# A change to a kernel

A Trainium2 kernel in Tile. Each change is traced through the code before it is run; then its result is given, and at the end why.

## The inputs

From the reference program:

~~~python
D_MODEL = 1024
BATCH = 1
SEQ = 256
DEPTH = 2
DEC_BATCH = 1
DEC_SEQ = 256
PAST_LEN = 128
GRID_W = 64
N_EVEN = (DEPTH + 1) // 2
N_ODD = DEPTH // 2
NA_HEADS = 8
NA_HEAD_DIM = 64
NA_WIDTH = NA_HEADS * NA_HEAD_DIM
NA_WIN_R = 8
NA_WIN_C = 16
SGU_WIDTH = 512
SGU_GROUPS = 4
SGU_GROUP_DIM = SGU_WIDTH // SGU_GROUPS
SGU_CHUNK = 128
MLA_HEADS = 8
MLA_Q_LORA = 256
MLA_KV_LORA = 128
MLA_NOPE = 64
MLA_ROPE = 32
MLA_V = 64
MLA_WIDTH = MLA_HEADS * MLA_V
MLA_Q_BLOCK = 128
ROPE_THETA = 10000.0
CONV_WIDTH = 512
CONV_K = 31
D_FF = 2816
FFN_CONV_K = 3
LN_EPS = 1e-5
RMS_EPS = 1e-6
ALPHA = (2 * DEPTH) ** 0.25
BETA = (8 * DEPTH) ** -0.25
EVEN_IN = 3 * NA_WIDTH + 2 * SGU_WIDTH
EVEN_MIX = NA_WIDTH + SGU_WIDTH
ODD_IN = MLA_Q_LORA + MLA_KV_LORA + MLA_ROPE + 2 * CONV_WIDTH
ODD_MIX = MLA_WIDTH + CONV_WIDTH
kernel_name = 'hybrid_natten_sgu_mla_conformer_encoder'
~~~

The reference program's inputs, by name, type and shape:

~~~text
x_prompt: float32 [1, 256, 1024]
x_sample: float32 [1, 256, 1024]
w_in_even: float32 [1, 1024, 2560]
rpb: float32 [1, 8, 15, 31]
sgu_ln_g: float32 [1, 512]
sgu_ln_b: float32 [1, 512]
sgu_w: float32 [1, 4, 128, 128]
sgu_b: float32 [1, 4, 128]
w_out_even: float32 [1, 1024, 1024]
w_in_odd: float32 [1, 1024, 1440]
q_norm_g: float32 [1, 256]
w_uq: float32 [1, 256, 768]
kv_norm_g: float32 [1, 128]
w_ukv: float32 [1, 128, 1024]
conv_w: float32 [1, 31, 512]
conv_b: float32 [1, 512]
conv_ln_g: float32 [1, 512]
conv_ln_b: float32 [1, 512]
w_out_odd: float32 [1, 1024, 1024]
ffn_w_up: float32 [2, 1024, 5632]
ffn_conv_w: float32 [2, 3, 5632]
ffn_conv_b: float32 [2, 5632]
ffn_w_down: float32 [2, 2816, 1024]
ln1_g: float32 [2, 1024]
ln1_b: float32 [2, 1024]
ln2_g: float32 [2, 1024]
ln2_b: float32 [2, 1024]
~~~

## The kernel

This version passes the check below. Parts that the changes do not touch are left out, as marked.

~~~python
from contextlib import ExitStack
import concourse.bass as bass
import concourse.tile as tile
from concourse import mybir
from concourse.masks import make_identity
# ... lines 6 to 11 stand in the diff
P = 128
D = 1024
KC = 8
S = 256
T = 512
NT = 4
ALPHA = 4.0 ** 0.25
# ... lines 19 to 24 stand in the diff
                  ("fw0", 44 * 4), ("fw1", 44 * 4), ("qg", 2), ("kvg", 1),
                  ("cw", 4 * 32), ("clg", 4), ("clb", 4)):
    PCOL[_name] = (_n, _w)
    _n += _w
NPAR = _n
class Ctx:
    pass
def bcast_rows(ap, offset, n):
    return bass.AP(ap.tensor, offset, [[0, P], [1, n]])
@with_exitstack
def tile_encoder(ctx: ExitStack, tc: tile.TileContext, I, O):
    nc = tc.nc
    const = ctx.enter_context(tc.tile_pool(name="const", bufs=1))
    rawp = ctx.enter_context(tc.tile_pool(name="rawp", bufs=4))
    wp = ctx.enter_context(tc.tile_pool(name="wp", bufs=12))
    actp = ctx.enter_context(tc.tile_pool(name="actp", bufs=30))
# ... lines 41 to 47 stand in the diff
        return f"{s}_{cnt[0]}"
    def act(shape, dt=F32, s="a"):
        return actp.tile(shape, dt, tag="act", name=nm(s))
    def tmp(shape, dt=F32, s="t"):
# ... lines 52 to 61 stand in the diff
        hi = wp.tile([P, 1024], F32R, tag="w", name=nm("whi"))
        nc.scalar.copy(out=hi[:, :n], in_=raw[:, :n])
        lo = wp.tile([P, 1024], F32R, tag="w", name=nm("wlo"))
        nc.vector.tensor_tensor(out=lo[:, :n], in0=raw[:, :n], in1=hi[:, :n].bitcast(F32), op=ALU.subtract)
        return hi, lo
    def split(dst, src, sl=slice(0, 512)):
        nc.scalar.copy(out=dst[:, 0, sl], in_=src)
        nc.vector.tensor_tensor(out=dst[:, 1, sl], in0=src, in1=dst[:, 0, sl].bitcast(F32), op=ALU.subtract)
    ident = const.tile([P, P], F32, name="ident")
    make_identity(nc, ident)
    par = const.tile([P, NPAR], F32, name="par")
    nc.scalar.dma_start(out=par, in_=I["par"])
    epsc = const.tile([P, 3], F32, name="epsc")
    nc.vector.memset(epsc[:, 0:1], LN_EPS)
    nc.vector.memset(epsc[:, 1:2], RMS_EPS)
    nc.vector.memset(epsc[:, 2:3], -0.5)
    def pc(name, i):
        o, _ = PCOL[name]
        return par[:, o + i:o + i + 1]
    def gemm_feat(ps, hi, lo, xT, seqs=(0, 1), n=KC):
        if len(seqs) == 2:
            tsl = slice(0, T)
        else:
            tsl = slice(seqs[0] * S, seqs[0] * S + S)
        for k in range(n):
            xh, xl = xT[k][:, 0, tsl], xT[k][:, 1, tsl]
            wh, wl = hi[:, k * P:(k + 1) * P], lo[:, k * P:(k + 1) * P]
            mm(ps[:, tsl], wh, xh, k == 0, False)
            mm(ps[:, tsl], wh, xl, False, False)
            mm(ps[:, tsl], wl, xh, False, k == n - 1)
    def gemm_tok(pss, xk, t, hi, lo, slices, first, last):
        xh, xl = xk[:, 0, t * P:(t + 1) * P], xk[:, 1, t * P:(t + 1) * P]
        for ps, sl in zip(pss, slices):
            n = sl.stop - sl.start
            mm(ps[:, :n], xh, hi[:, sl], first, False)
            mm(ps[:, :n], xh, lo[:, sl], False, False)
        for ps, sl in zip(pss, slices):
            n = sl.stop - sl.start
            mm(ps[:, :n], xl, hi[:, sl], False, last)
    def rstd_of(var, eps):
        r = small(2, "rstd")
        nc.vector.tensor_scalar(out=r[:, 0:1], in0=var, scalar1=eps, scalar2=None, op0=ALU.add)
        nc.gpsimd.tensor_tensor(out=r[:, 1:2], in0=r[:, 0:1], in1=epsc[:, 2:3], op=ALU.pow)
        return r[:, 1:2]
    def stats(srcs):
        st = sp.tile([P, 2, 6], F32, tag="st", bufs=4, name=nm("st"))
        for i, s_ in enumerate(srcs):
            nc.vector.bn_stats(out=st[:, i, :], in_=s_)
        mv = small(2, "mv")
        nc.vector.bn_aggr(out=mv, in_=st[:, :len(srcs), :])
        return mv[:, 0:1], rstd_of(mv[:, 1:2], LN_EPS)
    def normalize(out, src, mu, rstd):
        nc.vector.tensor_scalar(out=out, in0=src, scalar1=mu, scalar2=rstd, op0=ALU.subtract, op1=ALU.mult)
    xscr = [nc.dram_tensor(f"xscr{i}", (NT, P, D), F32, kind="Internal").ap() for i in range(3)]
# ... lines 116 to 146 stand in the diff
        banks = {}
        for t in range(NT):
# ... lines 149 to 155 stand in the diff
            if q == 1:
                sl = slice(s * S, s * S + S)
                for k in range(KC):
                    if s == 0:
                        xT.append(act([P, 2, T], F32R, "xT"))
                    src = banks[k // 2][:, (k % 2) * S:(k % 2) * S + S]
# ... lines 162 to 214 stand in the diff
            x = act([P, 2, T], F32R, "xT")
            split(x, xr[:, :T])
            xT.append(x)
            hi, lo = wload(I["wug"][k], 1024)
            for c in range(4):
                sl = slice(c * P, (c + 1) * P)
                mm(psu[c], hi[:, sl], x[:, 0, :], k == 0, False)
                mm(psu[c], hi[:, sl], x[:, 1, :], False, False)
                mm(psu[c], lo[:, sl], x[:, 0, :], False, k == KC - 1)
            for t in range(NT):
                gemm_tok([psg[t]], x, t, hi, lo, [slice(512, 1024)], k == 0, k == KC - 1)
        sgr = act([P, 1024], s="sgr")
        nc.gpsimd.dma_start(out=sgr, in_=bcast_rows(I["sgu_rows"], 0, 1024))
        sgb = act([P, 1024], s="sgb")
        nc.gpsimd.dma_start(out=sgb[:, :512], in_=bcast_rows(I["sgu_rows"], 1024, 512))
        nc.gpsimd.dma_start(out=sgb[:, 512:], in_=I["sgu_wT"])
        uT, vt = [], []
        for i in range(2):
            uT.append(act([P, 2, 512], s="uT"))
            vt.append(act([P, 2, 512], s="vt"))
        for c in range(4):
            nc.scalar.activation(out=uT[c // 2][:, c % 2, :], in_=psu[c], func=AF.Gelu_apprx_tanh)
        for t in range(NT):
            v = vt[t // 2][:, t % 2, :]
            nc.scalar.activation(out=v, in_=psg[t], func=AF.Gelu_apprx_tanh)
            mu, rstd = stats([v])
# ... lines 241 to 259 stand in the diff
                for rr in range(2):
                    rq = 2 * qt + rr
                    nc.gpsimd.dma_start(out=bias[rr * 64:rr * 64 + 64, :, qt].rearrange("p h r c -> p h (r c)"),
                                        in_=I["rpb"][:, 2 * p:2 * p + 2, 3 - rq:7 - rq, :].rearrange(
# ... lines 264 to 286 stand in the diff
            m = tmp([P, 512], s="sgm")
            nc.vector.tensor_tensor(out=m.rearrange("p (n q) -> p n q", n=4),
                                    in0=ps.rearrange("p (n q) -> p n q", n=4),
                                    in1=sgb[:, None, g * P:(g + 1) * P].broadcast_to([P, 4, P]), op=ALU.add)
# ... lines 291 to 357 stand in the diff
            for kk in range(2):
# ... lines 359 to 364 stand in the diff
            a = tmp([P, nh, 32], s="ra")
            b = tmp([P, nh, 32], s="rb")
            nc.vector.tensor_tensor(out=a, in0=src, in1=rope[:, q, 0:1, :].broadcast_to([P, nh, 32]), op=ALU.mult)
            nc.vector.tensor_tensor(out=b[:, :, 0:16], in0=src[:, :, 16:32],
                                    in1=rope[:, q, 1:2, 0:16].broadcast_to([P, nh, 16]), op=ALU.mult)
            nc.vector.tensor_tensor(out=b[:, :, 16:32], in0=src[:, :, 0:16],
# ... lines 371 to 468 stand in the diff
        last_up = None
        banks = {}
        order = [[(0, 1)], ] + [[(j,)] for j in range(2, NPAIR)]
        loaded = {}
        def conv(ps, ch):
            c = tmp([P, 2, S], s="cv")
            pv = ps.rearrange("p (s t) -> p s t", s=2)
            nc.scalar.activation(out=c, in_=pv, func=AF.Identity, scale=pc(fw, ch * 4 + 1), bias=pc(fw, ch * 4 + 3))
            nc.vector.scalar_tensor_tensor(out=c[:, :, 1:S], in0=pv[:, :, 0:S - 1], scalar=pc(fw, ch * 4),
                                           in1=c[:, :, 1:S], op0=ALU.mult, op1=ALU.add)
            nc.vector.scalar_tensor_tensor(out=c[:, :, 0:S - 1], in0=pv[:, :, 1:S], scalar=pc(fw, ch * 4 + 2),
                                           in1=c[:, :, 0:S - 1], op0=ALU.mult, op1=ALU.add)
            return c
        def evac(j, psg, psv):
            cg = conv(psg, 2 * j)
            cv = conv(psv, 2 * j + 1)
            nc.scalar.activation(out=cg, in_=cg, func=AF.Silu)
            nc.vector.tensor_tensor(out=cg, in0=cg, in1=cv, op=ALU.mult)
            g = act([P, 2, T], F32R, "gT")
            split(g, cg.rearrange("p s t -> p (s t)"))
            gT.append(g)
        def load(j):
            out = []
            for v in range(2):
                hi, lo = wload(wu[:, j, v].rearrange("p k n -> p (k n)"), 1024)
                out.append((bank(pA, "up"), hi, lo))
            return out
        head = [load(0), load(1)]
        for s in range(2):
            for hd in head:
                for ps, hi, lo in hd:
# ... lines 500 to 512 stand in the diff
                gemm_tok([psB[t]], gT[k], t, *w0[k], halves[1:], k == 0, False)
        psA = [bank(pA, "dn0") for _ in range(NT)]
        for k in range(2):
            for t in range(NT):
                gemm_tok([psA[t]], gT[k], t, *w0[k], halves[:1], k == 0, False)
        NL = 4
        after = None
        for k in range(2, NPAIR - NL):
            w = wload(wd[k], 1024)
# ... lines 522 to 528 stand in the diff
            for i in range(NL):
                gemm_tok([psA[t], psB[t]], gT[NPAIR - NL + i], t, *w[i], halves, False, i == NL - 1)
# ... lines 531 to 549 stand in the diff
        nc.vector.tensor_tensor(out=res.x[t], in0=res.x[t], in1=res.rows[1], op=ALU.add)
        nc.sync.dma_start(out=O["y"][t], in_=res.x[t])
def layout(inp):
    import numpy as np
    f = {k: np.asarray(v) for k, v in inp.items()}
    a = {}
    x = np.concatenate([f["x_prompt"][0], f["x_sample"][0]], axis=0)
    a["x"] = x.reshape(NT, P, D)
    a["xT"] = x.T.reshape(KC, P, T)
    wi = f["w_in_even"][0]
    a["wug"] = wi[:, 1536:2560].reshape(KC, P, 1024)
    a["wv"] = wi[:, 1024:1536].reshape(KC, P, 512).transpose(1, 0, 2)
    a["wqk"] = wi[:, :1024].reshape(KC, P, 2, 4, P).transpose(1, 3, 2, 0, 4).reshape(P, 8, KC, P)
    for i, n in enumerate(("w_out_even", "w_out_odd")):
        a[f"wout{i}"] = f[n][0].reshape(KC, P, 2, 512).transpose(1, 2, 0, 3)
    for l in range(2):
        a[f"wup{l}"] = f["ffn_w_up"][l].reshape(KC, P, 2, NPAIR, P).transpose(1, 3, 2, 0, 4)
        a[f"wdn{l}"] = f["ffn_w_down"][l].reshape(NPAIR, P, D)
    wo = f["w_in_odd"][0]
    a["wglu"] = wo[:, 416:].reshape(KC, P, 2, 4, P).transpose(1, 3, 2, 0, 4)
    a["wc"] = wo[:, :416].reshape(KC, P, 416).transpose(1, 0, 2)
    a["wuq"] = f["w_uq"][0].reshape(2, P, 768).transpose(1, 0, 2)
    a["wukv"] = f["w_ukv"][0].reshape(P, 8, 2, 64).transpose(0, 2, 1, 3).reshape(P, 1024)
    def cols(v):
        return v.reshape(-1, P).T
    par = []
    for n in ("ln1_g0", "ln1_b0", "ln2_g0", "ln2_b0", "ln1_g1", "ln1_b1"):
        par.append(cols(f[n[:-1]][int(n[-1])]))
    for l in range(2):
        w = np.concatenate([f["ffn_conv_w"][l], f["ffn_conv_b"][l][None]], axis=0)
        w = w.reshape(4, 2, NPAIR, P).transpose(3, 2, 1, 0)
        par.append(w.reshape(P, -1))
    par.append(cols(f["q_norm_g"][0]))
    par.append(cols(f["kv_norm_g"][0]))
    w = np.concatenate([f["conv_w"][0], f["conv_b"][0][None]], axis=0)
    par.append(w.reshape(32, 4, P).transpose(2, 1, 0).reshape(P, -1))
    par.append(cols(f["conv_ln_g"][0]))
    par.append(cols(f["conv_ln_b"][0]))
    a["par"] = np.concatenate(par, axis=1)
    a["rows"] = np.stack([f["ln1_g"][0], f["ln1_b"][0], f["ln2_g"][0], f["ln2_b"][0],
                          f["ln1_g"][1], f["ln1_b"][1], f["ln2_g"][1], f["ln2_b"][1]])
    a["sgu_rows"] = np.concatenate([f["sgu_ln_g"][0], f["sgu_ln_b"][0], f["sgu_b"][0].reshape(-1)])[None]
    a["sgu_wT"] = f["sgu_w"][0].transpose(2, 0, 1).reshape(P, 512)
    rp = np.pad(f["rpb"][0][:, 4:11], ((0, 0), (0, 0), (48, 48)), mode="edge")
    win = np.lib.stride_tricks.sliding_window_view(rp, 64, axis=2)
    a["rpb"] = win[:, :, ::-1, :].transpose(2, 0, 1, 3)
    c = np.arange(64)
    c0 = np.clip(c - 8, 0, 48)
    ok = (c[None, :] >= c0[:, None]) & (c[None, :] < c0[:, None] + 16)
    m = np.where(ok, np.float32(0), np.float32(-1e30)).astype(np.float32)
    a["mask"] = np.concatenate([m, m], axis=0)
    pos = np.arange(S, dtype=np.float32)
# ... lines 602 to 604 left out
    r = np.stack([np.concatenate([co, co], 1), np.concatenate([-si, si], 1)], axis=1)
    a["rope"] = r.reshape(2, P, 2, 32).transpose(1, 0, 2, 3).astype(np.float32)
    return {k: np.ascontiguousarray(v) for k, v in a.items()}
def kernel(**inputs):
# ... lines 609 to 613 left out
    I = {k: nc.dram_tensor("in_" + k, v.shape, mybir.dt.from_np(v.dtype), kind="ExternalInput").ap()
         for k, v in arrays.items()}
    O = {"y": nc.dram_tensor("out_y", (NT, P, D), F32, kind="ExternalOutput").ap()}
    with tile.TileContext(nc) as tc:
        tile_encoder(tc, I, O)
    r = run_bass_kernel_spmd(nc, [{"in_" + k: v for k, v in arrays.items()}], core_ids=[0])
    y = np.asarray(r.results[0]["out_y"]).reshape(2, 1, S, D)
    return y[0], y[1]
~~~

## The check

Each version is built for the chip and then run in the instruction-level simulator with its race detector on. The run must end, and the outputs must be finite and agree with the reference within bounds. A version can fail by a data race, a semaphore race, a deadlock, NaN or inf, wrong values, a read of memory that it has not written, or a refusal by the build. The simulator fills memory that was never written with NaN and refuses most reads of bytes that still belong to an earlier tile. Tile gives a tile its slot at its first write; tiles of one tag take their slots in the order in which the code first writes them, while other ready work may be reordered; a deadlock over slots is found when the kernel is built. The race detector takes semaphore waits and drains, with what follows from them, as order. Queue order serves between TensorE's matmuls and transposes, except in the row-tile case below; on another engine it does not order a compute instruction's write after an earlier compute instruction's read, whatever the distance. It also counts as data races, when nothing orders them, two engines on one PSUM bank and 32-partition quadrant, reads included; two matmuls from different row tiles of one tiling mode into one bank and quadrant; and two Pool instructions in which different Q7 cores both read or both write the same 16 partitions, the cores being counted from each operand's start partition. A wait on an engine's compute instruction covers its earlier compute instructions. Most reads of SBUF or PSUM bytes last written under another tensor's name are refused, padding included.

## Change 1, to the kernel above

~~~diff
--- before.py
+++ after.py
@@ -6,6 +6,7 @@
 from concourse._compat import with_exitstack
 F32 = mybir.dt.float32
 F32R = mybir.dt.float32r
+BF16 = mybir.dt.bfloat16
 AF = mybir.ActivationFunctionType
 ALU = mybir.AluOpType
 AX = mybir.AxisListType
@@ -19,6 +20,7 @@
 LN_EPS = 1e-5
 RMS_EPS = 1e-6
 NPAIR = 22
+NPOOL = 12
 PCOL = {}
 _n = 0
 for _name, _w in (("ln1_g0", 8), ("ln1_b0", 8), ("ln2_g0", 8), ("ln2_b0", 8), ("ln1_g1", 8), ("ln1_b1", 8),
@@ -41,7 +43,8 @@
     tp = ctx.enter_context(tc.tile_pool(name="tp", bufs=8))
     sp = ctx.enter_context(tc.tile_pool(name="sp", bufs=24))
     pA = ctx.enter_context(tc.tile_pool(name="pA", bufs=4, space=bass.MemoryType.PSUM))
-    pB = ctx.enter_context(tc.tile_pool(name="pB", bufs=4, space=bass.MemoryType.PSUM))
+    pB = ctx.enter_context(tc.tile_pool(name="pB", bufs=2, space=bass.MemoryType.PSUM))
+    pC = ctx.enter_context(tc.tile_pool(name="pC", bufs=2, space=bass.MemoryType.PSUM))
     cnt = [0]
     def nm(s):
         cnt[0] += 1
@@ -52,10 +55,23 @@
         return tp.tile(shape, dt, tag="tmp", name=nm(s))
     def small(w, s="s"):
         return sp.tile([P, w], F32, tag="small", name=nm(s))
+    class Ring:
+        def __init__(self, n, s):
+            self.t = [act([P, 2, 512], s=s) for _ in range(n)]
+            self.i = 0
+        def get(self):
+            j = self.i % (2 * len(self.t))
+            self.i += 1
+            return self.t[j // 2][:, j % 2, :].rearrange("p (a k) -> p a k", a=2)
     def bank(pool, s="ps"):
         return pool.tile([P, 512], F32, tag="b", name=nm(s))
+    last_mm = [None]
     def mm(out, lhsT, rhs, first, last):
-        nc.tensor.matmul(out=out, lhsT=lhsT, rhs=rhs, start=first, stop=last)
+        last_mm[0] = nc.tensor.matmul(out=out, lhsT=lhsT, rhs=rhs, start=first, stop=last)
+    def after_mm(ins, m):
+        tc.add_manual_dep(ins.ins, m.ins.name,
+                          mybir.DependencyInfo(mybir.DependencyClass.Sync, mybir.DependencyReason.DATA),
+                          reason="paced")
     def wload(src, n):
         raw = rawp.tile([P, 1024], F32, tag="raw", name=nm("raw"))
         nc.sync.dma_start(out=raw[:, :n], in_=src)
@@ -116,31 +132,35 @@
     class Res:
         def __init__(self, src, gi, after):
             self.x = []
+            self.sm = [small(4, "sm") for _ in range(NT)]
             self.rows = act([P, 1024], s="rowg"), act([P, 1024], s="rowb")
-            self.r = [None] * NT
             for t in range(NT):
                 x = act([P, 1024], s="xres")
-                ins = nc.gpsimd.dma_start(out=x, in_=src[t])
-                self.dep(ins, after)
+                after_mm(nc.gpsimd.dma_start(out=x, in_=src[t]), after)
                 self.x.append(x)
             for row, j in zip(self.rows, (0, 1)):
-                ins = nc.gpsimd.dma_start(out=row, in_=bcast_rows(I["rows"], (2 * gi + j) * D, D))
-                self.dep(ins, after)
-        def dep(self, ins, after):
-            if after is not None:
-                tc.add_manual_dep(ins.ins, after.ins.name,
-                                  mybir.DependencyInfo(mybir.DependencyClass.Sync, mybir.DependencyReason.DATA),
-                                  reason="late residual")
+                after_mm(nc.gpsimd.dma_start(out=row, in_=bcast_rows(I["rows"], (2 * gi + j) * D, D)), after)
         def add(self, t, ps, half):
             sl = slice(half * 512, half * 512 + 512)
             nc.vector.scalar_tensor_tensor(out=self.x[t][:, sl], in0=self.x[t][:, sl], scalar=ALPHA, in1=ps,
-                                           op0=ALU.mult, op1=ALU.add)
+                                           op0=ALU.mult, op1=ALU.add, accum_out=self.sm[t][:, half:half + 1])
+        def stat(self, t):
+            sm, x = self.sm[t], self.x[t]
+            nc.vector.tensor_scalar(out=sm[:, 2:3], in0=sm[:, 0:1], scalar1=sm[:, 1:2], scalar2=-1.0 / D,
+                                    op0=ALU.add, op1=ALU.mult)
+            junk = tmp([P, 1024], BF16, s="junk")
+            nc.scalar.activation(out=junk, in_=x, func=AF.Square, bias=sm[:, 2:3], accum_out=sm[:, 3:4])
+            v = small(2, "v")
+            nc.vector.tensor_scalar(out=v[:, 0:1], in0=sm[:, 3:4], scalar1=1.0 / D, scalar2=LN_EPS,
+                                    op0=ALU.mult, op1=ALU.add)
+            nc.gpsimd.tensor_tensor(out=v[:, 1:2], in0=v[:, 0:1], in1=epsc[:, 2:3], op=ALU.pow)
+            return sm[:, 2:3], v[:, 1:2]
         def norm(self, t):
             x = self.x[t]
-            mu, rstd = stats([x[:, 0:512], x[:, 512:1024]])
-            normalize(x, x, mu, rstd)
-        def affine(self, t):
-            nc.gpsimd.tensor_tensor(out=self.x[t], in0=self.x[t], in1=self.rows[0], op=ALU.mult)
+            nmu, rstd = self.stat(t)
+            nc.vector.tensor_scalar(out=x, in0=x, scalar1=nmu, scalar2=rstd, op0=ALU.add, op1=ALU.mult)
+        def affine(self, t, after):
+            after_mm(nc.gpsimd.tensor_tensor(out=self.x[t], in0=self.x[t], in1=self.rows[0], op=ALU.mult), after)
             nc.gpsimd.tensor_tensor(out=self.x[t], in0=self.x[t], in1=self.rows[1], op=ALU.add)
     def ln_to_feat(res, gname, bname, scr):
         xT = []
@@ -149,7 +169,7 @@
             s, q = divmod(t, 2)
             res.norm(t)
             if q == 0:
-                banks = [bank(pB, "lnT") for _ in range(4)]
+                banks = [bank(pB if i < 2 else pC, "lnT") for i in range(4)]
             for k in range(KC):
                 nc.tensor.transpose(banks[k // 2][:, (k % 2) * S + q * P:(k % 2) * S + q * P + P],
                                     res.x[t][:, k * P:(k + 1) * P], ident)
@@ -162,53 +182,49 @@
                     g, b = pc(gname, k), pc(bname, k)
                     xv = tmp([P, S], s="xv")
                     nc.scalar.activation(out=xv, in_=src, func=AF.Identity, scale=g, bias=b)
-                    nc.vector.tensor_copy(out=xT[k][:, 0, sl], in_=xv)
+                    nc.scalar.activation(out=xT[k][:, 0, sl], in_=src, func=AF.Identity, scale=g, bias=b)
                     nc.vector.tensor_tensor(out=xT[k][:, 1, sl], in0=xv, in1=xT[k][:, 0, sl].bitcast(F32),
                                             op=ALU.subtract)
-        for t in range(NT):
-            res.affine(t)
-            nc.gpsimd.dma_start(out=scr[t], in_=res.x[t])
-        return xT
-    def out_proj(wname, mixT, groups, src, gi, after, late=()):
-        res = Res(src, gi, after)
-        W = I[wname]
-        full = [slice(0, 512)]
-        def load(half, g):
+        def spill():
+            for t in range(NT):
+                res.affine(t, last_mm[0])
+                nc.gpsimd.dma_start(out=scr[t], in_=res.x[t])
+        return xT, spill
+    class OutProj:
+        def __init__(self, wname, mixT, g0, g1):
+            self.W, self.mixT, self.g = I[wname], mixT, (g0, g1)
+            self.ps = [None, None]
+        def load(self, half, g):
             out = {}
             for j in range(0, 4, 2):
-                hi, lo = wload(W[:, half, g[j]:g[j] + 2, :].rearrange("p k n -> p (k n)"), 1024)
+                hi, lo = wload(self.W[:, half, g[j]:g[j] + 2, :].rearrange("p k n -> p (k n)"), 1024)
                 for jj in range(2):
                     out[g[j] + jj] = (hi[:, jj * 512:(jj + 1) * 512], lo[:, jj * 512:(jj + 1) * 512])
             return out
-        g0, g1 = groups
-        ps0 = [bank(pA, "op0") for _ in range(NT)]
-        w = load(0, g0)
-        for k in g0:
-            for t in range(NT):
-                gemm_tok([ps0[t]], mixT[k], t, w[k][0], w[k][1], full, k == g0[0], False)
-        for f in late:
-            f()
-        ps1 = [bank(pB, "op1") for _ in range(NT)]
-        w = load(1, g0)
-        for k in g0:
-            for t in range(NT):
-                gemm_tok([ps1[t]], mixT[k], t, w[k][0], w[k][1], full, k == g0[0], False)
-        w = load(0, g1)
-        for k in g1:
-            for t in range(NT):
-                gemm_tok([ps0[t]], mixT[k], t, w[k][0], w[k][1], full, False, k == g1[-1])
-        for t in range(NT):
-            res.add(t, ps0[t], 0)
-        w = load(1, g1)
-        for t in range(NT):
-            for k in g1:
-                gemm_tok([ps1[t]], mixT[k], t, w[k][0], w[k][1], full, False, k == g1[-1])
-            res.add(t, ps1[t], 1)
-        return res
+        def step(self, k, t, half, w):
+            gemm_tok([self.ps[half][t]], self.mixT[k], t, w[k][0], w[k][1], [slice(0, 512)],
+                     k == self.g[0][0], k == self.g[1][-1])
+        def first(self, half):
+            self.ps[half] = [bank(pA, "op0") for _ in range(NT)] if half == 0 else dn_banks()
+            w = self.load(half, self.g[0])
+            for k in self.g[0]:
+                for t in range(NT):
+                    self.step(k, t, half, w)
+        def second(self, src, gi):
+            res = Res(src, gi, last_mm[0])
+            w = [self.load(h, self.g[1]) for h in range(2)]
+            for t in range(NT):
+                for h in range(2):
+                    for k in self.g[1]:
+                        self.step(k, t, h, w[h])
+                    res.add(t, self.ps[h][t], h)
+            return res
+    def dn_banks():
+        return [bank(pB if t < 2 else pC, "dn1") for t in range(NT)]
     def even_mixer():
         xT = []
         psu = [bank(pA, "u") for _ in range(4)]
-        psg = [bank(pB, "g") for _ in range(4)]
+        psg = dn_banks()
         for k in range(KC):
             xr = rawp.tile([P, 1024], F32, tag="raw", name=nm("xraw"))
             nc.sync.dma_start(out=xr[:, :T], in_=I["xT"][k])
@@ -241,19 +257,10 @@
             normalize(v, v, mu, rstd)
             nc.gpsimd.tensor_tensor(out=v, in0=v, in1=sgr[:, 0:512], op=ALU.mult)
             nc.gpsimd.tensor_tensor(out=v, in0=v, in1=sgr[:, 512:1024], op=ALU.add)
-        psv = [bank(pA, "v") for _ in range(NT)]
-        for k2 in range(4):
-            hi, lo = wload(I["wv"][:, 2 * k2:2 * k2 + 2, :].rearrange("p k n -> p (k n)"), 1024)
-            for kk in range(2):
-                k = 2 * k2 + kk
-                for t in range(NT):
-                    gemm_tok([psv[t]], xT[k], t, hi, lo, [slice(kk * 512, kk * 512 + 512)], k == 0, k == KC - 1)
-        V = [act([P, 2, 512], s="V") for _ in range(2)]
-        for t in range(NT):
-            nc.scalar.copy(out=V[t // 2][:, t % 2, :], in_=psv[t])
         mask = const.tile([P, 64], F32, name="mask")
         nc.gpsimd.dma_start(out=mask, in_=I["mask"])
         mixT = [None] * 8
+        biases = []
         for p in range(4):
             bias = act([P, 2, 2, 4, 64], s="bias")
             for qt in range(2):
@@ -264,23 +271,9 @@
                                             "p h r c -> p h (r c)"))
             bv = bias.rearrange("p a b c d -> p (a b c) d")
             nc.gpsimd.tensor_tensor(out=bv, in0=bv, in1=mask[:, None, :].broadcast_to([P, 16, 64]), op=ALU.add)
-            qk = act([P, 2, T], s="qk")
-            for j in range(2):
-                ps = bank(pA, "qk")
-                hi, lo = wload(I["wqk"][:, 2 * p + j].rearrange("p k n -> p (k n)"), 1024)
-                gemm_feat(ps, hi, lo, xT)
-                nc.scalar.copy(out=qk[:, j, :], in_=ps)
-            mixT[p] = act([P, 2, T], F32R, "mixT")
-            def post(ps, h, bias=bias):
-                sc = tmp([P, 2, S], s="sc")
-                nc.vector.scalar_tensor_tensor(out=sc, in0=ps, scalar=0.125,
-                                               in1=bias[:, h].rearrange("p a r c -> p a (r c)"),
-                                               op0=ALU.mult, op1=ALU.add)
-                return sc
-            attention(p, lambda h: qk[h * 64:(h + 1) * 64, 0, :], lambda h: qk[h * 64:(h + 1) * 64, 1, :],
-                      V, mixT[p], post, 1.0)
-        for g in range(4):
-            ps = bank(pA, "sg")
+            biases.append(bias)
+        def sgu(g):
+            ps = bank(pC, "sg")
             for n in range(NT):
                 mm(ps[:, n * P:(n + 1) * P], vt[n // 2][:, n % 2, g * P:(g + 1) * P],
                    sgb[:, 512 + g * P:512 + (g + 1) * P], True, True)
@@ -291,67 +284,118 @@
             nc.vector.tensor_tensor(out=m, in0=m, in1=uT[g // 2][:, g % 2, :], op=ALU.mult)
             mixT[4 + g] = act([P, 2, T], F32R, "mixT")
             split(mixT[4 + g], m)
-        return out_proj("wout0", mixT, ([4, 5, 6, 7], [0, 1, 2, 3]), I["x"], 0, None)
-    def attention(p, qh, kh, V, mix, post, scale):
+        psv = [bank(pA, "v") for _ in range(NT)]
+        for k2 in range(4):
+            hi, lo = wload(I["wv"][:, 2 * k2:2 * k2 + 2, :].rearrange("p k n -> p (k n)"), 1024)
+            for kk in range(2):
+                k = 2 * k2 + kk
+                for t in range(NT):
+                    gemm_tok([psv[t]], xT[k], t, hi, lo, [slice(kk * 512, kk * 512 + 512)], k == 0, k == KC - 1)
+        V = [act([P, 2, 512], s="V") for _ in range(2)]
+        for t in range(NT):
+            nc.scalar.copy(out=V[t // 2][:, t % 2, :], in_=psv[t])
+        for g in range(4):
+            sgu(g)
+        er, PTr = Ring(2, "er"), Ring(2, "PTr")
+        for p in range(4):
+            bias = biases[p]
+            qk = act([P, 2, T], s="qk")
+            for j in range(2):
+                ps = bank(pA, "qk")
+                hi, lo = wload(I["wqk"][:, 2 * p + j].rearrange("p k n -> p (k n)"), 1024)
+                gemm_feat(ps, hi, lo, xT)
+                nc.scalar.copy(out=qk[:, j, :], in_=ps)
+            mixT[p] = act([P, 2, T], F32R, "mixT")
+            def post(ps, h, sc, bias=bias):
+                nc.vector.scalar_tensor_tensor(out=sc, in0=ps, scalar=0.125,
+                                               in1=bias[:, h].rearrange("p a r c -> p a (r c)"),
+                                               op0=ALU.mult, op1=ALU.add)
+                return sc
+            attention(p, lambda h: qk[h * 64:(h + 1) * 64, 0, :], lambda h: qk[h * 64:(h + 1) * 64, 1, :],
+                      V, mixT[p], post, er, PTr)
+        flush_pv()
+        op = OutProj("wout0", mixT, [4, 5, 6, 7], [0, 1, 2, 3])
+        op.first(0)
+        op.first(1)
+        return op.second(I["x"], 0)
+    pend = []
+    def attention(p, qh, kh, V, mix, post, er, PTr):
         for s in range(2):
-            PT = act([P, 2, 2, S], s="PT")
+            PT = [PTr.get(), PTr.get()]
             pss = [bank(pB, "s").rearrange("p (a k) -> p a k", a=2) for _ in range(2)]
             for qt in range(2):
                 for h in range(2):
                     mm(pss[h][:, qt, :], qh(h)[:, s * S + qt * P:s * S + qt * P + P], kh(h)[:, s * S:s * S + S],
                        True, True)
             for h in range(2):
-                sc = post(pss[h], h)
-                mx = small(2, "mx")
-                nc.vector.tensor_reduce(out=mx, in_=sc, axis=AX.X, op=ALU.max)
+                e = er.get()
+                sc = post(pss[h], h, e)
                 nmx = small(2, "nmx")
-                nc.vector.tensor_scalar(out=nmx, in0=mx, scalar1=-scale, scalar2=None, op0=ALU.mult)
+                nc.vector.tensor_reduce(out=nmx, in_=sc, axis=AX.X, op=ALU.max, negate=True)
                 rs = small(2, "rs")
-                e = tmp([P, 2, S], s="e")
                 for qt in range(2):
-                    nc.scalar.activation(out=e[:, qt, :], in_=sc[:, qt, :], func=AF.Exp, scale=scale,
+                    nc.scalar.activation(out=e[:, qt, :], in_=sc[:, qt, :], func=AF.Exp,
                                          bias=nmx[:, qt:qt + 1], accum_out=rs[:, qt:qt + 1])
                 ri = small(2, "ri")
                 nc.vector.reciprocal(out=ri, in_=rs)
                 for qt in range(2):
                     nc.gpsimd.tensor_scalar(out=e[:, qt, :], in0=e[:, qt, :], scalar1=ri[:, qt:qt + 1], scalar2=None,
                                             op0=ALU.mult)
-                pt = bank(pB, "pt")
+                pt = bank(pC, "pt")
                 for kc in range(2):
                     for qt in range(2):
                         nc.tensor.transpose(pt[:, (2 * kc + qt) * P:(2 * kc + qt + 1) * P],
                                             e[:, qt, kc * P:(kc + 1) * P], ident)
-                nc.scalar.copy(out=PT[:, h], in_=pt.rearrange("p (k q) -> p k q", k=2))
-            pv = bank(pB, "pv")
-            for kc in range(2):
-                for h in range(2):
-                    mm(pv[h * 64:(h + 1) * 64, :S], V[s][:, kc, (2 * p + h) * 64:(2 * p + h + 1) * 64], PT[:, h, kc, :],
-                       kc == 0, kc == 1)
-            split(mix, pv[:, :S], slice(s * S, s * S + S))
-    def odd_mixer(xT):
-        CT = 4
-        dpad = []
-        for i in range(CT):
+                nc.scalar.copy(out=PT[h], in_=pt.rearrange("p (k q) -> p k q", k=2))
+            def pv_stage(s=s, PT=PT):
+                pv = bank(pC, "pv")
+                for kc in range(2):
+                    for h in range(2):
+                        mm(pv[h * 64:(h + 1) * 64, :S], V[s][:, kc, (2 * p + h) * 64:(2 * p + h + 1) * 64],
+                           PT[h][:, kc, :], kc == 0, kc == 1)
+                split(mix, pv[:, :S], slice(s * S, s * S + S))
+            flush_pv()
+            pend.append(pv_stage)
+    def flush_pv():
+        while pend:
+            pend.pop()()
+    def odd_mixer(xT, spill):
+        dpad = [None] * 4
+        def glu(idx, by_seq):
             pss = []
-            for j in range(2):
-                ps = bank(pA, "glu")
-                hi, lo = wload(I["wglu"][:, i, j].rearrange("p k n -> p (k n)"), 1024)
-                pss.append((ps, hi, lo))
-            if i < 2:
+            for i in idx:
+                for j in range(2):
+                    hi, lo = wload(I["wglu"][:, i, j].rearrange("p k n -> p (k n)"), 1024)
+                    pss.append((bank(pA, "glu"), hi, lo))
+            if by_seq:
                 for s in range(2):
                     for ps, hi, lo in pss:
                         gemm_feat(ps, hi, lo, xT, (s,))
             else:
                 for ps, hi, lo in pss:
                     gemm_feat(ps, hi, lo, xT)
-            sg = tmp([P, 512], s="sig")
-            nc.scalar.activation(out=sg, in_=pss[1][0], func=AF.Sigmoid)
-            d = act([P, 2, S + 30], s="dpad")
-            nc.gpsimd.memset(d[:, :, 0:15], 0.0)
-            nc.gpsimd.memset(d[:, :, S + 15:S + 30], 0.0)
-            nc.vector.tensor_tensor(out=d[:, :, 15:15 + S], in0=pss[0][0].rearrange("p (s t) -> p s t", s=2),
-                                    in1=sg.rearrange("p (s t) -> p s t", s=2), op=ALU.mult)
-            dpad.append(d)
+            for n, i in enumerate(idx):
+                sg = tmp([P, 512], s="sig")
+                nc.scalar.activation(out=sg, in_=pss[2 * n + 1][0], func=AF.Sigmoid)
+                d = act([P, 2, S + 30], s="dpad")
+                nc.gpsimd.memset(d[:, :, 0:15], 0.0)
+                nc.gpsimd.memset(d[:, :, S + 15:S + 30], 0.0)
+                nc.vector.tensor_tensor(out=d[:, :, 15:15 + S], in0=pss[2 * n][0].rearrange("p (s t) -> p s t", s=2),
+                                        in1=sg.rearrange("p (s t) -> p s t", s=2), op=ALU.mult)
+                dpad[i] = d
+            for i in idx:
+                if i % 2 == 0:
+                    acc.append(act([P, 2, 2, S], s="acc"))
+                    acc2.append(act([P, 2, 2, S], s="acc2"))
+                a, a2 = acc[-1][:, i % 2], acc2[-1][:, i % 2]
+                nc.vector.tensor_scalar(out=a, in0=dpad[i][:, :, 0:S], scalar1=pc("cw", i * 32),
+                                        scalar2=pc("cw", i * 32 + 31), op0=ALU.mult, op1=ALU.add)
+                nc.scalar.activation(out=a2, in_=dpad[i][:, :, 31 - NPOOL:31 - NPOOL + S], func=AF.Copy,
+                                     scale=pc("cw", i * 32 + 31 - NPOOL))
+        acc, acc2 = [], []
+        pr_ring = Ring(1, "pr")
+        glu((0, 1), True)
+        spill()
         psc = [bank(pA, "c") for _ in range(NT)]
         for k2 in range(4):
             hi, lo = wload(I["wc"][:, 2 * k2:2 * k2 + 2, :].rearrange("p k n -> p (k n)"), 832)
@@ -359,6 +403,10 @@
                 k = 2 * k2 + kk
                 for t in range(NT):
                     gemm_tok([psc[t]], xT[k], t, hi, lo, [slice(kk * 416, kk * 416 + 416)], k == 0, k == KC - 1)
+        craw = [act([P, 2, 512], s="craw") for _ in range(2)]
+        for t in range(NT):
+            nc.scalar.copy(out=craw[t // 2][:, t % 2, 0:416], in_=psc[t][:, 0:416])
+        glu((2,), False)
         rope = const.tile([P, 2, 2, 32], F32, name="rope")
         nc.gpsimd.dma_start(out=rope, in_=I["rope"])
         def apply_rope(out, src, q, nh):
@@ -371,98 +419,105 @@
                                     in1=rope[:, q, 1:2, 16:32].broadcast_to([P, nh, 16]), op=ALU.mult)
             nc.vector.tensor_tensor(out=out, in0=a, in1=b, op=ALU.add)
         cT = [act([P, 2, T], F32R, "cT") for _ in range(3)]
-        krT = act([P, T], s="krT")
-        ct_ps = [bank(pB, "cT") for _ in range(4)]
-        for t in range(NT):
-            c = tmp([P, 416], s="cn")
+        kT = [act([P, 2, T], s="kT") for _ in range(4)]
+        ct_ps = dn_banks()
+        for t in range(NT):
+            c = craw[t // 2][:, t % 2, :]
             for i, (o, w) in enumerate(((0, 256), (256, 128))):
                 ss = small(1, "ss")
-                nc.scalar.activation(out=c[:, o:o + w], in_=psc[t][:, o:o + w], func=AF.Square, accum_out=ss)
-                v = small(1, "v")
-                nc.vector.tensor_scalar(out=v, in0=ss, scalar1=1.0 / w, scalar2=None, op0=ALU.mult)
-                rstd = rstd_of(v, RMS_EPS)
-                nc.vector.tensor_scalar(out=c[:, o:o + w], in0=psc[t][:, o:o + w], scalar1=rstd, scalar2=None,
+                junk = tmp([P, 256], BF16, s="junk")
+                nc.scalar.activation(out=junk[:, :w], in_=c[:, o:o + w], func=AF.Square, accum_out=ss)
+                v = small(2, "v")
+                nc.vector.tensor_scalar(out=v[:, 0:1], in0=ss, scalar1=1.0 / w, scalar2=RMS_EPS, op0=ALU.mult, op1=ALU.add)
+                nc.gpsimd.tensor_tensor(out=v[:, 1:2], in0=v[:, 0:1], in1=epsc[:, 2:3], op=ALU.pow)
+                nc.vector.tensor_scalar(out=c[:, o:o + w], in0=c[:, o:o + w], scalar1=v[:, 1:2], scalar2=None,
                                         op0=ALU.mult)
-            apply_rope(c[:, None, 384:416], psc[t][:, None, 384:416], t % 2, 1)
+            apply_rope(c[:, None, 416:448], c[:, None, 384:416], t % 2, 1)
             for i in range(3):
                 nc.tensor.transpose(ct_ps[i][:, t * P:(t + 1) * P], c[:, i * P:(i + 1) * P], ident)
-            nc.tensor.transpose(ct_ps[3][0:32, t * P:(t + 1) * P], c[:, 384:416], ident)
+            nc.tensor.transpose(ct_ps[3][0:32, t * P:(t + 1) * P], c[:, 416:448], ident)
         for i in range(3):
             xv = tmp([P, 512], s="cv")
             g = pc("qg", i) if i < 2 else pc("kvg", 0)
             nc.scalar.activation(out=xv, in_=ct_ps[i], func=AF.Copy, scale=g)
             split(cT[i], xv)
-        nc.scalar.copy(out=krT[64:96, :], in_=ct_ps[3][0:32, :])
+        for i in range(4):
+            nc.scalar.copy(out=kT[i][64:96, :, :], in_=ct_ps[3][0:32, None, :].broadcast_to([32, 2, T]))
         wq = [wload(I["wuq"][:, k, :], 768) for k in range(2)]
         qT = [act([P, 2, T], s="qT") for _ in range(4)]
-        kT = [act([P, 2, T], s="kT") for _ in range(4)]
-        qtoks = []
         for t in range(NT):
             qtok = act([P, 8, 96], s="qtok")
             for hf in range(2):
-                ps = bank(pA, "q")
+                ps = bank(pB, "q")
                 for k in range(2):
                     gemm_tok([ps], cT[k], t, wq[k][0], wq[k][1], [slice(hf * 384, hf * 384 + 384)], k == 0, k == 1)
                 pv = ps[:, :384].rearrange("p (h d) -> p h d", h=4)
                 nc.scalar.copy(out=qtok[:, hf * 4:hf * 4 + 4, 0:64], in_=pv[:, :, 0:64])
                 apply_rope(qtok[:, hf * 4:hf * 4 + 4, 64:96], pv[:, :, 64:96], t % 2, 4)
-            qtoks.append(qtok)
+                ps = bank(pC, "qt")
+                for h in range(4):
+                    nc.tensor.transpose(ps[0:96, h * P:(h + 1) * P], qtok[:, hf * 4 + h, :], ident)
+                for h2 in range(2):
+                    nc.scalar.activation(out=qT[hf * 2 + h2][0:96, :, t * P:(t + 1) * P],
+                                         in_=ps[0:96, h2 * S:h2 * S + S].rearrange("p (h q) -> p h q", h=2),
+                                         func=AF.Copy, scale=96 ** -0.5)
         wkv = wload(I["wukv"], 1024)
         V = [act([P, 2, 512], s="V1") for _ in range(2)]
         for t in range(NT):
-            ps = bank(pA, "v1")
+            ps = bank(pB, "v1")
             gemm_tok([ps], cT[2], t, wkv[0], wkv[1], [slice(512, 1024)], True, True)
             nc.scalar.copy(out=V[t // 2][:, t % 2, :], in_=ps)
         for h in range(8):
-            ps = bank(pA, "k1")
+            ps = bank(pC, "k1")
             wh, wl = wkv[0][:, h * 64:(h + 1) * 64], wkv[1][:, h * 64:(h + 1) * 64]
             mm(ps[0:64, :], wh, cT[2][:, 0, :], True, False)
             mm(ps[0:64, :], wh, cT[2][:, 1, :], False, False)
             mm(ps[0:64, :], wl, cT[2][:, 0, :], False, True)
             nc.scalar.copy(out=kT[h // 2][0:64, h % 2, :], in_=ps[0:64, :])
-            nc.scalar.copy(out=kT[h // 2][64:96, h % 2, :], in_=krT[64:96, :])
-            ps = bank(pB, "q1")
-            for t in range(NT):
-                nc.tensor.transpose(ps[0:96, t * P:(t + 1) * P], qtoks[t][:, h, :], ident)
-            nc.vector.tensor_copy(out=qT[h // 2][0:96, h % 2, :], in_=ps[0:96, :])
+        glu((3,), False)
+        er, PTr = Ring(2, "er"), Ring(2, "PTr")
         mixT = [None] * 8
         for p in range(4):
             mixT[p] = act([P, 2, T], F32R, "mixT")
             attention(p, lambda h: qT[p][0:96, h, :], lambda h: kT[p][0:96, h, :], V, mixT[p],
-                      lambda ps, h: ps, 96 ** -0.5)
-        acc = []
-        for i in range(CT):
-            a = act([P, 2, S], s="acc")
-            nc.vector.tensor_scalar(out=a, in0=dpad[i][:, :, 0:S], scalar1=pc("cw", i * 32), scalar2=pc("cw", i * 32 + 31),
-                                    op0=ALU.mult, op1=ALU.add)
-            for j in range(1, 31):
+                      lambda ps, h, e: ps, er, PTr)
+        flush_pv()
+        op = OutProj("wout1", mixT, [0, 1, 2, 3], [4, 5, 6, 7])
+        op.first(0)
+        for i in range(4):
+            a, a2 = acc[i // 2][:, i % 2], acc2[i // 2][:, i % 2]
+            for j in range(1, 31 - NPOOL):
                 nc.vector.scalar_tensor_tensor(out=a, in0=dpad[i][:, :, j:j + S], scalar=pc("cw", i * 32 + j), in1=a,
                                                op0=ALU.mult, op1=ALU.add)
-            acc.append(a)
+            for j in range(32 - NPOOL, 31):
+                pr = pr_ring.get()
+                nc.scalar.activation(out=pr, in_=dpad[i][:, :, j:j + S], func=AF.Copy, scale=pc("cw", i * 32 + j))
+                nc.gpsimd.tensor_tensor(out=a2, in0=a2, in1=pr, op=ALU.add)
+            nc.vector.tensor_tensor(out=a, in0=a, in1=a2, op=ALU.add)
         def conv_ln():
-            back = [bank(pB, "cb") for _ in range(2)]
             for c in range(4):
                 mixT[4 + c] = act([P, 2, T], F32R, "mixT")
             ns = []
             for t in range(NT):
                 s, q = divmod(t, 2)
-                ps = bank(pB, "ct")
+                ps = bank(pC, "ct")
                 for c in range(4):
-                    nc.tensor.transpose(ps[:, c * P:(c + 1) * P], acc[c][:, s, q * P:(q + 1) * P], ident)
+                    nc.tensor.transpose(ps[:, c * P:(c + 1) * P], acc[c // 2][:, c % 2, s, q * P:(q + 1) * P], ident)
                 mu, rstd = stats([ps])
                 n = tmp([P, 512], s="cnm")
                 normalize(n, ps, mu, rstd)
                 ns.append(n)
             for c in range(4):
-                ps = bank(pB, "cb")
+                ps = bank(pC, "cb")
                 for t in range(NT):
                     nc.tensor.transpose(ps[:, t * P:(t + 1) * P], ns[t][:, c * P:(c + 1) * P], ident)
                 y = tmp([P, 512], s="cy")
                 nc.scalar.activation(out=y, in_=ps, func=AF.Silu, scale=pc("clg", c), bias=pc("clb", c))
                 split(mixT[4 + c], y)
         conv_ln()
-        return out_proj("wout1", mixT, ([0, 1, 2, 3], [4, 5, 6, 7]), xscr[1], 2, None)
-    def ffn(l, xT, src, gi):
+        op.first(1)
+        return op.second(xscr[1], 2)
+    def ffn(l, xT, spill, src, gi):
         wu, wd = I[f"wup{l}"], I[f"wdn{l}"]
         fw = f"fw{l}"
         gT = []
@@ -500,13 +555,14 @@
                     gemm_feat(ps, hi, lo, xT, (s,))
         for j in range(2):
             evac(j, head[j][0][0], head[j][1][0])
+        spill()
         for j in range(2, NPAIR):
             hd = load(j)
             for ps, hi, lo in hd:
                 gemm_feat(ps, hi, lo, xT)
             evac(j, hd[0][0], hd[1][0])
         halves = (slice(0, 512), slice(512, 1024))
-        psB = [bank(pB, "dn1") for _ in range(NT)]
+        psB = dn_banks()
         w0 = [wload(wd[k], 1024) for k in range(2)]
         for k in range(2):
             for t in range(NT):
@@ -522,7 +578,7 @@
             for t in range(NT):
                 gemm_tok([psA[t], psB[t]], gT[k], t, *w, halves, False, False)
             if k == 10:
-                after = nc_last()
+                after = last_mm[0]
         res = Res(src, gi, after)
         w = [wload(wd[k], 1024) for k in range(NPAIR - NL, NPAIR)]
         for t in range(NT):
@@ -531,19 +587,13 @@
             res.add(t, psA[t], 0)
             res.add(t, psB[t], 1)
         return res
-    last_mm = [None]
-    _mm = mm
-    def mm(out, lhsT, rhs, first, last):
-        last_mm[0] = nc.tensor.matmul(out=out, lhsT=lhsT, rhs=rhs, start=first, stop=last)
-    def nc_last():
-        return last_mm[0]
     res = even_mixer()
-    xT = ln_to_feat(res, "ln1_g0", "ln1_b0", xscr[0])
-    res = ffn(0, xT, xscr[0], 1)
-    xT = ln_to_feat(res, "ln2_g0", "ln2_b0", xscr[1])
-    res = odd_mixer(xT)
-    xT = ln_to_feat(res, "ln1_g1", "ln1_b1", xscr[2])
-    res = ffn(1, xT, xscr[2], 3)
+    xT, spill = ln_to_feat(res, "ln1_g0", "ln1_b0", xscr[0])
+    res = ffn(0, xT, spill, xscr[0], 1)
+    xT, spill = ln_to_feat(res, "ln2_g0", "ln2_b0", xscr[1])
+    res = odd_mixer(xT, spill)
+    xT, spill = ln_to_feat(res, "ln1_g1", "ln1_b1", xscr[2])
+    res = ffn(1, xT, spill, xscr[2], 3)
     for t in range(NT):
         res.norm(t)
         nc.vector.tensor_tensor(out=res.x[t], in0=res.x[t], in1=res.rows[0], op=ALU.mult)
~~~

### Trace

1. Hunks in order.
- Constants: `BF16`, `NPOOL = 12`.
- PSUM: `pB` goes from 4 banks to 2; `pC` is new with 2.
- `Ring` (halves of `act` tiles), `last_mm`, `after_mm`.
- `Res`: four `sm` tiles, `accum_out` in `add`, new `stat`, paced `affine`.
- `ln_to_feat`: banks over `pB`/`pC`, hi part written by ScalarE, deferred `spill`; `OutProj`, `dn_banks`.
- `even_mixer`: biases first, then V, `sgu` on `pC`, rings.
- `attention`: `negate=True`, in-place exp, deferred `pv_stage`.
- `odd_mixer`: `glu`, `craw`, rope into 416:448, new q transposes, taps split into `acc`/`acc2`.
- `ffn` and top level: `spill`, `dn_banks`.

2. Space. PSUM: 4+2+2 = 8 tiles of 512 fp32, the 8 banks that the Trainium skill (PSUM — Partial Sum Buffer) states. `acc` [P,2,2,256] fp32 is 4096 B, the size of `xT`. `junk` [P,1024] bf16 is 2048 B, the size of a `tmp([P, 512])`. No pool grows.

3. Can the 30 `act` slots run out in the even mixer? First writes: xT 8, sgr, sgb (10), uT, vt (14), biases (18), V (20), mixT[4..7] (24). After `sgu`, sgr, sgb, uT and vt are free: 18. Rings add 4, qk 1, mixT[0] 1: 24. Each later trip frees a bias and a qk and adds a qk and a mixT, so 24 is the peak. `Res` adds 6 to 8 mixT.

4. The odd mixer. Entry: xT 8 + res 6 = 14. `glu((0,1))`: dpad 2, acc, acc2: 18. `spill()` frees 6: 12. craw: 14. `glu((2,))`: 17. cT 3 and kT 4 in, craw out: 22. qtok0 and qT 4: 27; each qtok is freed by its transposes. V: 28 at most. `glu((3,))` writes dpad after the gemm that frees xT. Attention holds dpad 4, acc 4, kT 4, qT 4, V 2, rings 4, mixT 4 = 26. `pr_ring` takes its slot at `activation(out=pr, ...)`, after attention. All counts stay below 30.

5. `ffn`: 8 + 6 + gT 2 = 16, then `spill()` frees 6. Its wait is on the last head matmul, which needs no `act` slot. At j=21, xT 8 + gT 21 = 29 and gT[21] is the 30th. `Res` follows k=10, with xT and gT[0..10] free.

6. Can two-bank pools form a cycle? Attention s=0: `pss` takes both `pB`; each `pt` on `pC` is freed by `nc.scalar.copy(out=PT[h], ...)`. s=1: two more `pt`, then `pv` for s=0, which needs only those copies. In `ln_to_feat`, banks 2,3 wait for `ps[1][2]`, `ps[1][3]`, freed by `res.add(t, ...)`, traced earlier. `ct_ps` is drained by the cT and kT copies before "q" and "qt". `conv_ln` cycles `pC` while `op.first(0)` holds `pA`; `op.first(1)` comes after it, and the unused `back` banks are gone. `wp`: `second` holds 8 of 12, `glu((0,1))` 8, wq+wkv+glu 10 at most.

7. Does the deferred PV read an overwritten PT? `PTr.get()` gives halves 0,1 (p0,s0), 2,3 (p0,s1), 0,1 (p1,s0). `flush_pv()` at the end of (p0,s1) traces the read of 0,1 before (p1,s0) rewrites them. The read of 2,3 is traced at the end of (p1,s0), before (p1,s1). The last stage runs in the outer `flush_pv()`, before `OutProj` reads `mixT[3]`. `p`, `mix`, `V` belong to each call's frame; `s`, `PT` are bound as defaults. Each `e` half is last read by transposes within its own trip.

8. Softmax. Even: `post` writes `sc` into `e`, `nmx` is minus the maximum, exp works in place; the old scale was 1.0. Odd: `96 ** -0.5` is applied when qT is written, to all 96 rows, so exp(ps − max) equals the old expression. `rs` is written per column by `accum_out`. Whether the builder accepts `negate` is not printed, and the Trainium skill does not say.

9. Layer norm. `add(t, ps, half)` writes `sm[:, 0:1]` and `sm[:, 1:2]`; both `second` (h=0,1) and `ffn` call both halves for each t. `stat` forms −(s0+s1)/1024, then the sum of `Square(x + nmu)` into column 3, then (v/1024+eps)^−0.5. All four columns are written before they are read. The Trainium skill (ScalarE activation tables) states that the accumulator adds the fp32 results, so the bf16 `junk` costs no precision; it lies in SBUF, so the PSUM width rule does not touch it. The instruction has one PSUM tensor input, `ps`. The reduction that `accum_out` performs on `scalar_tensor_tensor` is not printed; both candidates, a sum or `op1`, are add.

10. The hi part: `activation(out=xT[k][:, 0, sl], in_=src, ...)` computes the same value as `xv`, from the same engine, so no second engine meets that bank. lo = xv − hi is unchanged.

11. `spill` and DRAM. `spill()` writes `scr[t]` and is traced before `Res` reads `src[t]`: in `ffn` after evac 0,1, in the odd mixer before `op.second(xscr[1], 2)`. The loads also wait on a much later matmul. `last_mm[0]` is never None at these calls. `affine` overwrites `x` after the transposes, since it waits on a later TensorE instruction.

12. `craw`. Columns 0:416 are written by the copy from `psc[t]`; 416:448 by `apply_rope`, which reads 384:416. Transposes read 0:384 and 416:448. Columns 448:512 are never read. `ct_ps[3][0:32]` is filled for t=0..3 and broadcast to `kT[i][64:96, :, :]`; rows 0:64 come from "k1" for h=0..7. `kT[p][0:96]` is complete.

13. q transposes. hf=1, h2=1: columns 256:512 hold heads 6,7 and go to `qT[3][0:96, :, t*P...]`, matching `qT[p][0:96, h, :]` for p=3. hf=0, h2=0 gives heads 0,1 in `qT[0]`. Only partitions 0:96 are written and read.

14. Taps. `a`: tap 0 with bias column 31, then `range(1, 19)`. `a2`: tap 19, then `range(20, 31)`. That is 31 taps, as `CONV_K`. `acc[-1][:, i % 2]` gives acc[0] for i=0,1 and acc[1] for i=2,3, agreeing with `acc[i // 2]`. `pr` alternates two halves of shape [P,2,256]; the GpSimd adds have all operands in SBUF from partition 0, so each core keeps its own 16 partitions.

15. `OutProj.step`: start at `g[0][0]`, stop at `g[1][-1]`, one group per bank. Odd `first(0)` and `first(1)` use mixT[0..3]; `second` uses mixT[4..7] after `conv_ln()`. Even `first` uses mixT[4..7] from `sgu`.

16. Weighing. No slot count, index or unwritten read leads to a failure. What remains is possible only: a refusal of `negate` or of `accum_out` on `scalar_tensor_tensor`, neither decided by printed lines. The riskiest new access is the deferred read of `PT[h]` from a four-half ring, closed by `flush_pv()` standing before `pend.append(pv_stage)`. The version is expected to pass.

Verdict before the run: it passes the check (chance of passing: 66 in 100).

### Result

The version passed the check.

## Why change 1 passed

A near version deadlocked:

~~~text
DeadlockException: Deadlock detected!
Tile glu_723_4649 (needed by I-4657, InstMatmult from kernel.py::70) is waiting for a slot of tag 'b' of pool 'pA' (bufs=4); all of that tag's slots are held by c_704_4519, c_705_4520, c_706_4521, c_707_4522.
Tile whi_850_5117 (needed by I-5118, InstTensorCopy from kernel.py::79) is waiting for a slot of tag 'w' of pool 'wp' (bufs=12); all of that tag's slots are held by whi_721_4645, whi_725_4652, whi_783_4854, whi_786_4860, whi_829_5042, whi_846_5110, wlo_722_4647, wlo_726_4654, wlo_784_4856, wlo_787_4862, wlo_830_5044, wlo_847_5112.
[cut]
~~~

From that version to this one:

~~~diff
--- before.py
+++ after.py
@@ -404,4 +404,7 @@
                 for t in range(NT):
                     gemm_tok([psc[t]], xT[k], t, hi, lo, [slice(kk * 416, kk * 416 + 416)], k == 0, k == KC - 1)
+        craw = [act([P, 2, 512], s="craw") for _ in range(2)]
+        for t in range(NT):
+            nc.scalar.copy(out=craw[t // 2][:, t % 2, 0:416], in_=psc[t][:, 0:416])
         glu((2,), False)
         rope = const.tile([P, 2, 2, 32], F32, name="rope")
@@ -420,17 +423,18 @@
         ct_ps = dn_banks()
         for t in range(NT):
-            c = tmp([P, 416], s="cn")
+            c = craw[t // 2][:, t % 2, :]
             for i, (o, w) in enumerate(((0, 256), (256, 128))):
                 ss = small(1, "ss")
-                nc.scalar.activation(out=c[:, o:o + w], in_=psc[t][:, o:o + w], func=AF.Square, accum_out=ss)
-                v = small(1, "v")
-                nc.vector.tensor_scalar(out=v, in0=ss, scalar1=1.0 / w, scalar2=None, op0=ALU.mult)
-                rstd = rstd_of(v, RMS_EPS)
-                nc.vector.tensor_scalar(out=c[:, o:o + w], in0=psc[t][:, o:o + w], scalar1=rstd, scalar2=None,
+                junk = tmp([P, 256], BF16, s="junk")
+                nc.scalar.activation(out=junk[:, :w], in_=c[:, o:o + w], func=AF.Square, accum_out=ss)
+                v = small(2, "v")
+                nc.vector.tensor_scalar(out=v[:, 0:1], in0=ss, scalar1=1.0 / w, scalar2=RMS_EPS, op0=ALU.mult, op1=ALU.add)
+                nc.gpsimd.tensor_tensor(out=v[:, 1:2], in0=v[:, 0:1], in1=epsc[:, 2:3], op=ALU.pow)
+                nc.vector.tensor_scalar(out=c[:, o:o + w], in0=c[:, o:o + w], scalar1=v[:, 1:2], scalar2=None,
                                         op0=ALU.mult)
-            apply_rope(c[:, None, 384:416], psc[t][:, None, 384:416], t % 2, 1)
+            apply_rope(c[:, None, 416:448], c[:, None, 384:416], t % 2, 1)
             for i in range(3):
                 nc.tensor.transpose(ct_ps[i][:, t * P:(t + 1) * P], c[:, i * P:(i + 1) * P], ident)
-            nc.tensor.transpose(ct_ps[3][0:32, t * P:(t + 1) * P], c[:, 384:416], ident)
+            nc.tensor.transpose(ct_ps[3][0:32, t * P:(t + 1) * P], c[:, 416:448], ident)
         for i in range(3):
             xv = tmp([P, 512], s="cv")
~~~

The tightest place is pool `pA` (bufs=4) in `odd_mixer`. `psc = [bank(pA, "c") for _ in range(NT)]` takes all four slots, and this change puts `glu((2,), False)`, which needs two more through `bank(pA, "glu")`, right behind it. A tile takes a slot at its first write, as the check states, and keeps it until its last access, read or write, is done.

The lines that keep it right are `craw = [act([P, 2, 512], s="craw") ...]` and `nc.scalar.copy(out=craw[t // 2][:, t % 2, 0:416], in_=psc[t][:, 0:416])`. These four copies are the only readers of `psc`. They stand before `glu((2,), False)` and need only two `act` slots, so the banks come free without any later TensorE work.

In the near version, `Square`, the scaling and `apply_rope` read `psc[t]` after `glu((2,), False)`. The message shows `glu_723_4649` waiting for tag 'b' of `pA`, held by `c_704_4519` to `c_707_4522`, with all twelve `wp` slots full behind it. The message is cut before the closing link. Likely those readers waited for `tmp` slots, which are first written in code order behind the `sg` tile of `glu`, itself waiting on the blocked matmuls. The pass settles nothing about the chip; not run there.

The trace in hindsight. Step 6 asked about pool cycles but covered `pB`, `pC`, `wp` and, of `pA`, only `op.first(0)` beside `conv_ln`; it never tested `pA` with four `psc` banks ahead of `glu((2,), False)`, the nearest risk. Step 12 checked `craw` for columns only, and step 16 named the `PT` ring as riskiest.

In step 4 the counts 17 and 26 rightly leave out `pr_ring`: its tile gets its slot at its first write, `activation(out=pr, ...)`, which stands after `op.first(0)`.

Steps 8 and 9 rested on unprinted builder behaviour; the pass settles `negate=True` and `accum_out` for the simulator.

To carry over. When a change moves a GEMM that takes PSUM banks ahead of the readers of tiles that fill the same pool, list those readers and check that each can run, slots included, without the moved GEMM.
